# A change to a kernel

A Trainium2 kernel in raw Bass. Each change is traced through the code before it is run; then its result is given, and at the end why.

## The inputs

From the reference program:

~~~python
D_MODEL = 1024
BATCH = 1
SEQ = 256
DEPTH = 2
DEC_BATCH = 1
DEC_SEQ = 32
PAST_LEN = 256
CHUNK = 64
MIX_W = 256
N_BRANCH = 4
NORM_EPS = 1e-6
A_HEADS = 4
A_HEAD = 64
A_DECAY_LORA = 32
A_AAA_LORA = 32
A_GATE_LORA = 64
A_GN_EPS = 64e-5
A_SIZES = (MIX_W, MIX_W, MIX_W, A_DECAY_LORA, A_AAA_LORA, A_GATE_LORA)
A_PROJ = sum(A_SIZES)
B_HEADS = 4
B_HEAD = 64
B_IDX_HEADS = 4
B_IDX_DIM = 32
B_TOPK = 256
B_QBLOCK = 128
B_SIZES = (B_HEADS * B_HEAD, B_HEAD, B_HEAD, B_IDX_HEADS * B_IDX_DIM, B_IDX_DIM, B_IDX_HEADS)
B_PROJ = sum(B_SIZES)
C_GROUPS = 4
C_GROUP_W = MIX_W // C_GROUPS
C_WINDOWS = (2, 4, 8, 16)
C_STATE = max(C_WINDOWS) - 1
D_HEADS = 4
D_KV_HEADS = 2
D_GROUP = D_HEADS // D_KV_HEADS
D_HEAD = 64
WINDOW = 128
D_SIZES = (D_HEADS * D_HEAD, D_KV_HEADS * D_HEAD, D_KV_HEADS * D_HEAD)
D_PROJ = sum(D_SIZES)
GATE_PROJ = N_BRANCH * D_MODEL
TOP_SIZES = (A_PROJ, B_PROJ, MIX_W, D_PROJ, GATE_PROJ)
P_IN = sum(TOP_SIZES)
REL_BUCKETS = 32
REL_MAX_DIST = 128
~~~

The reference program's inputs, by name, type and shape:

~~~text
x_prompt: float32 [1, 256, 1024]
x_sample: float32 [1, 32, 1024]
state_a_shift: float32 [2, 1, 1, 896]
state_a_wkv: float32 [2, 1, 4, 64, 64]
cache_b_k: float32 [2, 1, 256, 64]
cache_b_v: float32 [2, 1, 256, 64]
cache_b_idx: float32 [2, 1, 256, 32]
state_c_pool: float32 [2, 1, 15, 256]
cache_d_k: float32 [2, 1, 128, 2, 64]
cache_d_v: float32 [2, 1, 128, 2, 64]
norm_mix: float32 [2, 1024]
w_in: float32 [2, 1024, 6308]
a_mu: float32 [2, 896]
a_w0: float32 [2, 256]
a_w2: float32 [2, 32, 256]
a_a0: float32 [2, 256]
a_a2: float32 [2, 32, 256]
a_g2: float32 [2, 64, 256]
a_kk: float32 [2, 4, 64]
a_ka: float32 [2, 4, 64]
a_rk: float32 [2, 4, 64]
a_ln_w: float32 [2, 4, 64]
a_ln_b: float32 [2, 4, 64]
b_qn: float32 [2, 64]
b_kn: float32 [2, 64]
c_w: float32 [2, 4, 64, 64]
c_scale: float32 [2, 256]
d_qn: float32 [2, 64]
d_kn: float32 [2, 64]
d_sink: float32 [2, 4]
rel_bias: float32 [32, 8]
w_branch: float32 [2, 4, 256, 1024]
w_out: float32 [2, 1024, 1024]
norm_ffn: float32 [2, 1024]
f_gate: float32 [1, 1024, 2816]
f_up: float32 [1, 1024, 2816]
f_down: float32 [1, 2816, 1024]
router: float32 [1, 1024, 8]
e_gate: float32 [1, 8, 1024, 3584]
e_up: float32 [1, 8, 1024, 3584]
e_down: float32 [1, 8, 3584, 1024]
~~~

## The kernel

This version passes the check below. Parts that the changes do not touch are left out, as marked.

~~~python
from contextlib import ExitStack
import numpy as np
import concourse.bass as bass
from concourse import mybir
F32 = mybir.dt.float32
F32R = mybir.dt.float32r
I32 = mybir.dt.int32
U32 = mybir.dt.uint32
ALU = mybir.AluOpType
ACT = mybir.ActivationFunctionType
AXX = mybir.AxisListType.X
P = 128
D = 1024
KD = D // P
TP, TS = 256, 32
T = TP + TS
# ... lines 17 to 19 left out
CST = 15
CHUNK = 64
BLK = [(0, 128), (128, 128), (256, 32)]
# ... lines 23 to 36 left out
ZC = CST + TP + CST + TS
# ... lines 38 to 56 left out
for _name, _n in (("ident", 128), ("mean_d", 128), ("sum64", 128), ("twice", 128), ("four", 128),
                  ("upper", 256), ("lower", 128), ("half", 2), ("adm", 384), ("win", 384),
                  ("reset", 288), ("cnt", 32), ("rw", 2), ("before", 128), ("flip", 128), ("ones", 128), ("iota", CAP)):
# ... lines 60 to 73 stand in the diff
        self.n = {}
    def __call__(self, name, k=1):
        self.n[name] = self.n.get(name, 0) + k
        return self.n[name]
def build(nc, a, o):
    with ExitStack() as ctx:
# ... lines 80 to 90 left out
        ps = ctx.enter_context(nc.psum_tensor("ps", [P, 8, 512], F32))
# ... lines 92 to 97 left out
        zq_ = sb("zq", 6 * T)
        zv_ = sb("zv", T)
        zi_ = sb("zi", T)
        zk_ = sb("zk", T)
# ... lines 102 to 120 left out
        with ExitStack() as mixers_only:
            m_, za_, zs_, ga_, arena, table, ar_, bt_, kt_, lw_, aa_, gg_, kk_, bonus_, t1_, yo_ = (
                mixers_only.enter_context(nc.sbuf_tensor(name, [P, cols], F32))
                for name, cols in (("m", KD * T), ("za", 7 * T), ("zs", 7 * T), ("gate_a", KD * T), ("arena", ARENA),
                                   ("rel_table", 8 * JW), ("ar", 4 * T), ("bt", 2 * T), ("kt", 2 * T),
                                   ("log_decay", 2 * T), ("rate_a", 2 * T), ("gate_g", 2 * T), ("kk", 2 * T),
                                   ("bonus", 2 * T), ("t1", 2 * T), ("y_a", 2 * T)))
        with ExitStack() as experts_only:
            with ExitStack() as same_place:
                unit6_r = same_place.enter_context(nc.sbuf_tensor("unit6_r", [P, UNIT], F32R))
                yhi = same_place.enter_context(nc.sbuf_tensor("y_hi", [P, D], F32R))
            (unit6, hg_tm, his_, hg_hi, hg_lo, htm_hi, htm_lo, ylo, G_, Sel, eh_hi, eh_lo, egate, eact, wcol, wslot,
             rall_) = (
                experts_only.enter_context(nc.sbuf_tensor(name, [P, cols], dt))
                for name, cols, dt in (
                    ("unit6", UNIT, F32), ("hg_tm", D, F32), ("unit_hi", HIS * UNIT, F32R), ("hg_hi", 2 * KD * CAP, F32R),
                    ("hg_lo", 2 * KD * CAP, F32R), ("h_tm_hi", 3 * D, F32R), ("h_tm_lo", 3 * D, F32R),
                    ("y_lo", D, F32R), ("G", 3 * CAP, F32R), ("Sel", T, F32R),
# ... lines 139 to 146 left out
        def room_of(kind, c):
            if kind == "down":
                return (4 + 3 * c) % 4
            return (({"gate": 0, "up": 1}[kind]) if c == 0 else 3 * c - 1 + (kind == "up")) % 4
# ... lines 151 to 155 left out
        zq = v3(zq_, 6, T)
        zv, zi, zk = zv_[:, :], zi_[:, :], zk_[:, :]
        zc = v3(zc_, 2, ZC)
        y = {0: v3(yo_, 2, T), 1: v3(kk_, 2, T), 2: v3(kk_, 2, T), 3: v3(aa_, 2, T)}
        oT = y[0]
# ... lines 161 to 164 left out
        log_w, rate, gate_g, kk, bonus, t1, bt, kt = (v3(t, 2, T) for t in (lw_, aa_, gg_, kk_, bonus_, t1_, bt_, kt_))
# ... lines 166 to 174 left out
        ident = c_("ident", 128)
# ... lines 176 to 184 left out
        at_ = cut((("lg", 1152), ("bm", 1152), ("PT", 1024), ("work", 288), ("kdup", T), ("kirep", T), ("vB", 192),
                   ("vD", 384), ("wi", 12), ("m8", 8), ("rstd", 6 * T)))
# ... lines 187 to 206 left out
        vB = at_("vB").rearrange("p (b v) -> p b v", b=3)
        vD = at_("vD").rearrange("p (b v) -> p b v", b=3)
# ... lines 209 to 244 left out
        def _(sp):
            def load(n, src):
                sp.dma_start(slot[:, n % RING], src).then_inc(s[f"ring_full_{n % RING}"], 16)
# ... lines 248 to 274 left out
            def load_unit(q, src):
                sp.dma_start(unit(q), src).then_inc(s[f"unit_full_{q % SLOTS}"], 16)
# ... lines 277 to 314 left out
        def _(pool):
# ... lines 316 to 321 left out
            for l in range(L):
# ... lines 323 to 333 left out
                if l:
                    def low(c, i):
                        for q, kind in enumerate(("gate", "up")):
# ... lines 337 to 359 left out
                pool.dma_start(o["ki"][l], zk[0:32]).then_inc(s["out_done"], 16)
                pool.dma_start(o["d_v"][l], zv).then_inc(s["out_done"], 16)
# ... lines 362 to 364 left out
                pool.dma_start(o["b_kv"][l], zq[:, 2]).then_inc(s["out_done"], 16)
                pool.dma_start(o["d_k"][l], zq[:, 5]).then_inc(s["out_done"], 16)
                pool.wait_ge(s["S_up"], 5 * (l + 1))
                for k, i in enumerate((4, 6)):
# ... lines 369 to 372 left out
        def _(pe):
# ... lines 374 to 381 left out
            def free_upto(first, l, k):
                to_mix = MIX - RING if l == L - 1 else MIX
                done = min(k // 3, to_mix) if freed[0] < to_mix else k // 3
                if done > freed[0]:
                    first.then_inc(s["mix_free" if freed[0] < to_mix else "chunk_free"], done - freed[0])
                    freed[0] = done
# ... lines 388 to 392 left out
            def col_tile(l, key, bank, signal, keep=0, h_waits=False):
                take(l, key)
                w = sheet(l, key).rearrange("p (k c) -> p k c", k=KD)
                src = m if key[0] == "out" else h
                for k in range(KD):
                    if h_waits:
                        pe.wait_ge(s["h_made"], n("h_made"))
                    i = mm(ps[:, bank, 0:T], w[:, k, :], src[:, k], start=(k == 0), stop=(k == KD - 1))
                    if k == 0:
                        free_upto(i, l, SHEET_AT[key] - keep)
                i.then_inc(s[signal], 1)
            def in_tiles(l, t0, t1):
                for t in range(t0, t1):
                    if t >= 2:
                        pe.wait_ge(s["in_made"], 18 * l + t - 1)
                    col_tile(l, ("in", t), t % 2, "in_full", h_waits=(t == 0))
            def gates_a(l, d0, d1):
                for d in range(d0, d1):
                    if d >= 2:
# ... lines 412 to 418 stand in the diff
                pe.wait_ge(s["lora_made"], n("lora_made"))
                pe.wait_ge(s["layer_in"], n("layer_in", 16 * 12))
                for j in range(2):
                    cj = slice(128 * j, 128 * j + 128)
                    mm(ps[:, 2 + j, 0:T], lora[0:32, cj], t1[0:32, 0], start=True, stop=True)
                    mm(ps[:, 4 + j, 0:T], lora[32:64, cj], zs[32:64, 6], start=True, stop=True)
                    i = mm(ps[:, 6 + j, 0:T], lora[64:128, cj], t1[64:128, 0], start=True, stop=True)
                i.then_inc(s["lora_full"], 1)
            def head_sums(src, bank, made, signal):
                if made:
                    pe.wait_ge(s[made], n(made))
                for j in range(2):
                    i = mm(ps[:, bank + j, 0:T], c_("sum64", 128), src[:, j], start=True, stop=True)
                i.then_inc(s[signal], 1)
# ... lines 433 to 437 left out
            def pool_products():
                pe.wait_ge(s["pooled"], n("pooled"))
                for j in range(2):
                    i = mm(ps[:, 2 + j, 0:ZC - CST], cw[:, 128 * j:128 * j + 128], pa[:, j, CST:ZC], start=True, stop=True)
# ... lines 442 to 453 stand in the diff
                pe.wait_ge(s["table_in"], 16 * 8)
                for hh in range(8):
                    if hh >= 4:
                        pe.wait_ge(s["flip_made"], hh - 3)
                    mm(ps[:, 2 + hh % 4, :], c_("flip", 128), T_rel[:, hh, :], start=True, stop=True) \
                        .then_inc(s["flip_full"], 1)
                pe.wait_ge(s["flip_made"], 8)
            def index_scores(b):
                t0, nt = BLK[b]
# ... lines 463 to 472 left out
            def logits(kind, b):
                t0, nt = BLK[b]
                nk = (128, 256)[b] if b < 2 else 0
                for hh in range(4):
                    j, par = hh // 2, hh % 2
                    r = slice(64 * par, 64 * par + 64)
                    q = zq[r, j + (0 if kind == "B" else 3), t0:t0 + nt]
                    k = kdup[r] if kind == "B" else zq[r, 5]
# ... lines 481 to 492 left out
            def turn_probs(kind, b):
                t0, nt = BLK[b]
                pe.wait_ge(s["prob_made"], n("prob_made"))
                for kb, (k0, nk) in enumerate(key_blocks(kind, b)):
                    for hh in range(4):
                        bank = 6 + kb if b < 2 else 6
                        c0 = 128 * hh if b < 2 else 128 * kb + 32 * hh
                        i = nc.tensor.transpose(ps[0:nk, bank, c0:c0 + nt], lg[0:nt, hh, k0:k0 + nk], ident[0:nt, 0:nt])
                i.then_inc(s["pt_full"], 1)
            def weighted(kind, b):
                t0, nt = BLK[b]
# ... lines 504 to 506 left out
                for hh in range(4):
                    j, par = hh // 2, hh % 2
                    for kb, (k0, nk) in enumerate(kbs):
                        new = b < 2 or kb == len(kbs) - 1
                        if kind == "B":
                            v = vB[0:nk, kb if b < 2 else 2] if new else vbc3[:, kb]
                        else:
                            v = (vD[0:nk, kb if b < 2 else 2] if new else dvc[:, :])[:, 64 * par:64 * par + 64]
                        i = mm(ps[64 * par:64 * par + 64, 2, nt * j:nt * j + nt], v, pt[0:nk, kb, hh, 0:nt],
# ... lines 516 to 522 stand in the diff
                        take(l, ("branch", br, d // 4))
                    take(l, key)
                    if done:
                        pe.wait_ge(s["sig_made"], 24 * l + done)
                w = sheet(l, key).rearrange("p (k c) -> p k c", k=KD)
                for k in range(k0, k1):
                    i = mm(ps[:, 0, 0:T], w[:, k, :], h[:, k], start=(k == 0), stop=(k == KD - 1))
                    if k == 0:
                        free_upto(i, l, SHEET_AT[key] - d % 4 - 1)
# ... lines 532 to 565 stand in the diff
                    else:
                        gate_part(l, br, last, 0, 4)
                        turn_probs(kind, b)
                        gate_part(l, br, last, 4, 8)
                    branch_part(l, br, last)
                    weighted(kind, b)
                pe.wait_ge(s["pv_read"], n("pv_read"))
            def out_tiles(l):
                pe.wait_ge(s["merged"], 32 * (l + 1))
                for d in range(KD):
                    if d >= 2:
                        pe.wait_ge(s["out_added"], KD * l + d - 1)
                    col_tile(l, ("out", d), d % 2, "out_full")
# ... lines 579 to 585 stand in the diff
                nch = nt // cs
                levels = 5 if cs == 64 else 4
                for bank, lhs in ((2, bt), (4, kt)):
# ... lines 589 to 599 left out
                for bank, (s0, s1) in ((2, (AR[:, :, 0], zs[:, 4:6])), (3, (bt, kt))):
                    for q, src in enumerate((s0, s1)):
                        for j in range(2):
                            i = nc.tensor.transpose(ps[0:nt, bank, 256 * q + 128 * j:256 * q + 128 * j + 128],
                                                    src[:, j, tk], ident)
# ... lines 605 to 618 left out
                        i = mm(ps[0:nt, 5, nt * hh:nt * hh + nt], BM[0:nt, hh, 0, 0:nt], LM[0:nt, hh, 0:nt],
                               start=True, stop=True)
                    i.then_inc(s["XY_full"], 1)
# ... lines 622 to 628 stand in the diff
                        pe.wait_ge(s["P_up"], n("P_up"))
                    for hh in range(4):
                        i = mm(ps[0:nt, 6, nt * hh:nt * hh + nt], LM[0:nt, hh, 0:nt], Pm[0:nt, hh, 0:nt],
# ... lines 632 to 639 left out
                for hh in range(4):
                    i = mm(ps[0:nt, 2, 128 * hh:128 * hh + 128], Pm[0:nt, hh, 0:nt],
# ... lines 642 to 648 stand in the diff
                pe.wait_ge(s["GH_up"], n("GH_up"))
                for j in range(2):
# ... lines 651 to 654 left out
                    i = mm(ps[:, 3, oc], ident, AR[:, j, 1, tk], start=False, stop=True)
                i.then_inc(s["QT_full"], 1)
# ... lines 657 to 663 stand in the diff
                        i = mm(ps[:, 4, 256 * c + 128 * j:256 * c + 128 * j + 128],
                               GM[0:nt, c, 0, 2 * j:2 * j + 2, :].rearrange("p h k -> p (h k)"),
# ... lines 666 to 671 left out
                for c in range(nch):
# ... lines 673 to 680 left out
                        i = mm(ps[:, 5, jc], AT[:, c, j, :], SS[:, si, j, :], start=False, stop=True)
                    i.then_inc(s["S_full"], 1)
# ... lines 683 to 689 stand in the diff
                        hh = 2 * j + par
                        out = ps[64 * par:64 * par + 64, 6, oc]
# ... lines 692 to 700 left out
            def dense():
# ... lines 702 to 719 left out
                def gu(c, i):
                    sheet_of("gate", c, i, 2 * (i % 2))
# ... lines 722 to 745 left out
            def experts():
                pe.wait_ge(s["router_in"], 16)
                for b, (t0, nt) in enumerate(BLK):
# ... lines 749 to 756 left out
                for b, (t0, nt) in enumerate(BLK):
                    for half in range(2):
                        for k in range(4):
                            i = nc.tensor.transpose(ps[0:nt, 1 + 2 * b + half, 128 * k:128 * k + 128],
                                                    h[:, 4 * half + k, t0:t0 + nt], ident)
                        i.then_inc(s["htm_full"], 1)
                pe.wait_ge(s["member_made"], 1)
                for b, (t0, nt) in enumerate(BLK):
                    for b2 in range(b + 1):
                        n2 = BLK[b2][1]
# ... lines 767 to 770 left out
                for b2 in range(3):
                    n2 = BLK[b2][1]
                    i = mm(ps[:, 0, 32:40], c_("ones", 128, n2), rmem[0:n2, b2], start=(b2 == 0), stop=(b2 == 2))
                i.then_inc(s["rank_full"], 1)
                def gather(w, bank):
                    for b, (t0, nt) in enumerate(BLK):
                        for src in (htm_hi, htm_lo):
                            i = mm(ps[0:CAP, bank, :], G[0:nt, b, :], src[0:nt, b, 512 * w:512 * w + 512],
                                   start=(b == 0 and src is htm_hi), stop=(b == 2 and src is htm_lo))
                    i.then_inc(s["hg_full"], 1)
                def turn_tokens(w, bank):
                    for k in range(4):
                        i = nc.tensor.transpose(ps[:, bank, CAP * k:CAP * k + CAP],
                                                hg_tm[0:CAP, 512 * w + 128 * k:512 * w + 128 * k + 128], ident[0:CAP, 0:CAP])
# ... lines 785 to 790 left out
                def select():
                    for b, (t0, nt) in enumerate(BLK):
                        nc.tensor.transpose(ps[0:CAP, 7, t0:t0 + nt], G32[0:nt, b, :], ident[0:nt, 0:nt])
                    for b, (t0, nt) in enumerate(BLK):
# ... lines 795 to 808 left out
                def turn(g0, g):
                    pe.wait_ge(s["eact_made"], g0 + g + 1)
                    for c in range(2):
                        i = nc.tensor.transpose(ps[:, 2, 128 * c:128 * c + CAP], eact[0:CAP, 128 * c:128 * c + 128],
                                                ident[0:CAP, 0:CAP])
# ... lines 814 to 831 left out
                def expert(it2, h, first, last):
# ... lines 833 to 839 left out
                    for j in range(PAIRS):
# ... lines 841 to 850 left out
                        if not first and 1 <= j <= 4:
# ... lines 852 to 855 left out
                        if j == 5:
                            if not first:
# ... lines 858 to 860 left out
                        if not last and 8 <= j <= 11:
                            w = j % 2
                            if j == 8:
                                pe.wait_ge(s["route_made"], it + h + 2)
                                if not first:
# ... lines 866 to 878 left out
                        if not first and 1 <= j <= 4:
# ... lines 880 to 919 left out
            for l in range(L):
# ... lines 921 to 932 left out
                head_sums(t1, 2, "kk_sq", "kk_full")
                in_tiles(l, 12, 15)
                head_sums(t1, 4, "rk_made", "rk_full")
# ... lines 936 to 938 left out
                qk_norm()
                gates_a(l, 2, 4)
# ... lines 941 to 957 stand in the diff
                norm_mean(6)
                if l == 0:
# ... lines 960 to 964 left out
        def _(act):
# ... lines 966 to 973 left out
            def in_tiles(l):
                dest = [za[:, t] for t in range(7)] + [zq[:, 0], zq[:, 1], zq[:, 2], zi, zk, None, None, zq[:, 3],
                                                      zq[:, 4], zq[:, 5], zv]
                for t in range(18):
                    act.wait_ge(s["in_full"], n("in_full"))
                    if dest[t] is not None:
                        fn(dest[t], ps[:, t % 2, 0:T], ACT.Copy).then_inc(s["in_made"], 1)
                    else:
                        fn(zc[:, t - 12, CP0:CP0 + TP], ps[:, t % 2, 0:TP], ACT.Copy)
                        fn(zc[:, t - 12, CS0:ZC], ps[:, t % 2, TP:T], ACT.Copy).then_inc(s["in_made"], 1)
# ... lines 984 to 992 left out
                fn(rstd, zq, ACT.Square).then_inc(s["qk_sq"], 1)
            def lora_in():
                act.wait_ge(s["zs_made"], n("zs_made"))
                fn(t1[0:32, 0], zs[0:32, 6], ACT.Tanh)
                fn(t1[64:128, 0], zs[64:128, 6], ACT.Sigmoid).then_inc(s["lora_made"], 1)
            def lora_out():
# ... lines 999 to 1003 left out
                fn(gate_g, ps[:, 6:8, 0:T], ACT.Copy).then_inc(s["lora_read"], 1)
                act.wait_ge(s["kk_raw"], n("kk_raw"))
                fn(t1, kk, ACT.Square).then_inc(s["kk_sq"], 1)
            def gates_a(d0, d1):
                for d in range(d0, d1):
                    act.wait_ge(s["ga_full"], n("ga_full"))
# ... lines 1010 to 1020 left out
                fn(rstd, rstd, ACT.Sqrt).then_inc(s["qk_rt"], 1)
            def prep():
# ... lines 1023 to 1030 stand in the diff
                act.wait_ge(s["idx_full"], n("idx_full"))
                fn(relu[0:nt, :, 0:nk], ps[0:nt, 2:6, 0:nk], ACT.Relu, scale=float(32 ** -0.5 * 0.5)) \
                    .then_inc(s["idx_read"], 1)
            def exps(kind, b):
                t0, nt = BLK[b]
                nk = (128, 256, 288 if kind == "B" else 160)[b]
                act.wait_ge(s["lg_made"], n("lg_made"))
                if kind == "D":
# ... lines 1039 to 1043 left out
            def turn_out(kind, b):
                t0, nt = BLK[b]
                act.wait_ge(s["pt_full"], n("pt_full"))
                if b < 2:
                    for kb in range(b + 1):
                        i = fn(PT[:, kb], ps[:, 6 + kb, :].rearrange("p (h q) -> p h q", h=4), ACT.Copy)
                else:
                    full = 2 if kind == "B" else 1
                    fn(at_("PT")[:, 0:128 * full], ps[:, 6, 0:128 * full], ACT.Copy)
                    i = fn(at_("PT")[0:TS, 128 * full:128 * full + 128], ps[0:TS, 6, 128 * full:128 * full + 128], ACT.Copy)
                i.then_inc(s["pt_made"], 1)
            def weighted_out(kind, b):
                t0, nt = BLK[b]
                act.wait_ge(s["pv_full"], n("pv_full"))
# ... lines 1058 to 1064 stand in the diff
                fn(sig2[:, done % 2], ps[:, 0, 0:T], ACT.Sigmoid).then_inc(s["sig_made"], 1)
            def attention(l):
                for kind, b, br, tiles, ahead in STEPS:
                    if ahead is not None:
                        index_relu(ahead)
                    sigmoid(l, br, tiles[0])
                    exps(kind, b)
                    if len(tiles) == 3:
                        sigmoid(l, br, tiles[1])
                    turn_out(kind, b)
                    sigmoid(l, br, tiles[-1])
                    weighted_out(kind, b)
            def rwkv_block(l, b):
                t0, nt = BLK[b]
                nch = 2 if nt == 128 else 1
                levels = 5 if nch == 2 else 4
                act.wait_ge(s["wT_full"], n("wT_full"))
                fn(AV[0:nt, :, 0, :], ps[0:nt, 2, 0:256].rearrange("p (h k) -> p h k", h=4), ACT.Copy)
                fn(TV[0:nt], ps[0:nt, 2, 256:512], ACT.Copy)
                for c in range(nch):
                    if nch == 2:
                        fn(Vm[0:nt, c], ps[0:nt, 2, 256:512], ACT.Copy, scale=c_("half", 1, nt, c))
                    else:
                        fn(Vm[0:nt, c], ps[0:nt, 2, 256:512], ACT.Copy)
                fn(TBK[0:nt], ps[0:nt, 3, :].rearrange("p (c k) -> p c k", c=2), ACT.Copy).then_inc(s["T_up"], 1)
                act.wait_ge(s["akv_full"], n("akv_full"))
                fn(AV[0:nt, :, 1, :], ps[0:nt, 7, 0:256].rearrange("p (h k) -> p h k", h=4), ACT.Copy) \
                    .then_inc(s["akv_up"], 1)
                for lv in range(1, levels):
                    act.wait_ge(s["XY_full"], n("XY_full"))
# ... lines 1095 to 1112 stand in the diff
            def head_norm():
                act.wait_ge(s["oc_made"], n("oc_made"))
                fn(t1, oT, ACT.Square).then_inc(s["oc_sq"], 1)
                act.wait_ge(s["var_eps"], n("var_eps"))
                fn(kk, kk, ACT.Sqrt).then_inc(s["gn_rt"], 1)
            def dense():
                def high(kind, c, i):
                    q = ("gate", "up", "down").index(kind)
                    fn(w_hi[:, room_of(kind, i)], slot[:, (MIX + i) % RING, q, :], ACT.Copy) \
# ... lines 1122 to 1128 left out
                def step(c, i, rounds=0, last=False):
                    high("up", c + 1, i + 1)
                    high("down", c, i)
                    if not last:
# ... lines 1133 to 1135 left out
                        high("gate", c + 2, i + 2)
                    silu(c + 1, i + 1)
                landed(0)
                high("gate", 0, 0)
                high("up", 0, 0)
                for k in range(KD):
                    act.wait_ge(s["h_made"], KD + k + 1)
                    fn(h_hi[:, k], h[:, k], ACT.Copy).then_inc(s["h_hi_made"], 1)
                landed(1)
                high("gate", 1, 1)
# ... lines 1146 to 1154 left out
            def experts():
                for b, (t0, nt) in enumerate(BLK):
                    for half in range(2):
                        act.wait_ge(s["htm_full"], 2 * b + half + 1)
                        fn(htm_hi[0:nt, b, 512 * half:512 * half + 512], ps[0:nt, 1 + 2 * b + half, :], ACT.Copy) \
# ... lines 1160 to 1162 left out
                fn(rtmp[0:TS, 2:3], rtmp[0:TS, 2:3], ACT.Exp).then_inc(s["top_exp"], 1)
                def gathered(number, w, bank):
                    act.wait_ge(s["hg_full"], number)
                    fn(hg_tm[0:CAP, 512 * w:512 * w + 512], ps[0:CAP, bank, :], ACT.Copy).then_inc(s["hgtm_made"], 1)
                def tokens_high(number, hp, w, bank):
                    act.wait_ge(s["hgT_full"], number)
                    fn(hg_hi[:, hp, 4 * w:4 * w + 4], ps[:, bank, :].rearrange("p (k c) -> p k c", k=4), ACT.Copy) \
                        .then_inc(s["hghi_made"], 1)
                def high(u0, f0, q):
                    act.wait_ge(s[f"unit_full_{q % SLOTS}"], f0 + 16 * (q // SLOTS + 1))
                    act.wait_ge(s["unit_done"], u0 + q + SLOTS - HIS + 1)
                    fn(unit_hi(q), unit(q), ACT.Copy).then_inc(s["uhi_made"], 1)
# ... lines 1175 to 1177 left out
                def turned_out(g0, g):
                    act.wait_ge(s["eT_full"], g0 + g + 1)
                    fn(eh_hi, ps[:, 2, 0:256].rearrange("p (b c) -> p b c", b=2), ACT.Copy).then_inc(s["eh_hi_made"], 1)
                def expert(it2, h, first, last):
# ... lines 1182 to 1184 left out
                    for j in range(PAIRS):
# ... lines 1186 to 1188 left out
                        if j == 0 and not first:
                            act.wait_ge(s["unit_done"], u0 + PER_EXPERT * h + 1 + SLOTS + 1)
                            act.wait_ge(s["sel_made"], it + h)
                            fn(yhi[0:CAP, :].rearrange("p (b c) -> p b c", b=2), ps[0:CAP, other:other + 2, :], ACT.Copy,
# ... lines 1193 to 1197 left out
                        if j == 5:
                            act.wait_ge(s["sel_full"], it + h + 1)
                            fn(wslot[0:CAP, 0:1], ps[0:CAP, 7, T:T + 1], ACT.Copy)
                            fn(Sel[0:CAP, :], ps[0:CAP, 7, 0:T], ACT.Copy).then_inc(s["sel_made"], 1)
# ... lines 1202 to 1235 left out
                for half in range(2):
                    fn(yhi[0:CAP, 512 * half:512 * half + 512], ps[0:CAP, 5 + half, :], ACT.Copy,
                       scale=wslot[0:CAP, 0:1]).then_inc(s["yhi_made"], 1)
            act.wait_ge(s["const_in"], 16)
            for l in range(L):
# ... lines 1241 to 1247 left out
                    act.wait_ge(s["const_rest_in"], 16)
                in_tiles(l)
# ... lines 1250 to 1264 stand in the diff
        def _(dve):
            n = Seen()
# ... lines 1267 to 1280 left out
            def time_shift(l):
# ... lines 1282 to 1284 left out
                for k, t in enumerate((TP - 1, T - 1)):
# ... lines 1286 to 1297 left out
            def rwkv_vectors(l):
# ... lines 1299 to 1310 left out
                for j in range(2):
                    i = v.scalar_tensor_tensor(t1[:, j], zs[:, j], pv_("a_rk", j), zs[:, 2 + j], ALU.mult, ALU.mult)
# ... lines 1313 to 1324 left out
            def qk_norm():
# ... lines 1326 to 1329 left out
                for t, gain in enumerate(("b_qn", "b_qn", "b_kn", "d_qn", "d_qn", "d_kn")):
                    r1 = 64 if t == 2 else P
                    i = v.scalar_tensor_tensor(zq[0:r1, t], zq[0:r1, t], pv_(gain, 0, 0, r1), rstd[0:r1, t], ALU.mult,
                                               ALU.mult)
                i.then_inc(s["qk_made"], 1)
            def pooling(l):
# ... lines 1336 to 1344 left out
                for r, buf in ((lo, pa), (hi, pb)):
                    first = buf[r, :, CST:CST + 16]
                    i = v.tensor_tensor(first, first, const[r, CC["cnt"]:CC["cnt"] + 32].rearrange("p (j t) -> p j t", j=2),
# ... lines 1348 to 1354 left out
            def pool_out():
                dve.wait_ge(s["pool_full"], n("pool_full"))
                for j in range(2):
                    v.tensor_scalar(y[2][:, j, 0:TP], ps[:, 2 + j, 0:TP], pv_("c_scale", j), None, ALU.mult)
                    i = v.tensor_scalar(y[2][:, j, TP:T], ps[:, 2 + j, CS0 - CST:ZC - CST], pv_("c_scale", j), None, ALU.mult)
# ... lines 1360 to 1368 stand in the diff
            def index_sums(b):
                t0, nt = BLK[b]
# ... lines 1371 to 1380 left out
            def choose(b, r0, r1):
                t0, nt = BLK[b]
# ... lines 1383 to 1389 left out
            def relation(kind, b):
                t0, nt = BLK[b]
# ... lines 1392 to 1394 left out
            def mask(kind, b):
                t0, nt = BLK[b]
# ... lines 1397 to 1404 left out
            def scores(kind, b):
                t0, nt = BLK[b]
                nk = (128, 256, 288 if kind == "B" else 160)[b]
                rel = relation(kind, b) if (kind, b) == ("D", 2) else bm[0:nt, :, 0:nk]
# ... lines 1409 to 1412 left out
                if kind == "D":
# ... lines 1414 to 1418 left out
            def probs(kind, b):
                t0, nt = BLK[b]
                nk = (128, 256, 288 if kind == "B" else 160)[b]
                dve.wait_ge(s["exp_made"], n("exp_made"))
                if kind == "D":
# ... lines 1424 to 1427 left out
            def attention(l):
                mask("D", 0)
                for i, (kind, b, br, tiles, ahead) in enumerate(STEPS):
                    scores(kind, b)
                    merge(l, br, tiles[0], tiles[0] + 1)
                    if ahead is not None:
                        index_sums(ahead)
                    probs(kind, b)
                    if ahead is not None:
                        choose(ahead, 0, 4)
                    if len(tiles) == 3:
                        merge(l, br, tiles[1], tiles[1] + 1)
                    if ahead is not None:
                        choose(ahead, 4, 9)
                    if i < 5:
                        mask(*STEPS[i + 1][0:2])
# ... lines 1444 to 1452 stand in the diff
                        g, bank = sig2[:, k % 2], 1
                    if br == 2:
                        v.tensor_tensor(m[:, d], g, ps[:, bank, 0:T], ALU.mult).then_inc(s["merged"], 1)
                    else:
                        then(v.tensor_tensor(g, g, ps[:, bank, 0:T], ALU.mult))
                        v.tensor_tensor(m[:, d], m[:, d], g, ALU.add).then_inc(s["merged"], 1)
            def rwkv_block(l, b):
                t0, nt = BLK[b]
# ... lines 1461 to 1480 left out
                v.tensor_tensor(Pm[0:nt, :, 0:nt], BM[0:nt, :, 0, 0:nt],
                                ident[0:nt, 0:nt].unsqueeze(1).to_broadcast([nt, 4, nt]), ALU.add).then_inc(s["P_up"], 1)
                n("P_up")
                for lv in range(1, levels + 1):
# ... lines 1485 to 1488 left out
                    v.tensor_tensor(Pm[0:nt, :, 0:nt], Pm[0:nt, :, 0:nt],
                                    ps[0:nt, 6, 0:4 * nt].rearrange("p (h t) -> p h t", h=4), ALU.add) \
# ... lines 1491 to 1497 stand in the diff
                        i = v.tensor_scalar(GM[0:nt, c], GH[0:nt], c_("half", 1, nt, c), None, ALU.mult)
# ... lines 1499 to 1505 stand in the diff
                                ident.unsqueeze(1).to_broadcast([P, 2 * nch, P]), ALU.add).then_inc(s["AT_up"], 1)
                for c in range(nch):
# ... lines 1508 to 1510 left out
                    for j in range(2):
                        i = v.scalar_tensor_tensor(SS[:, so, j, :], ps[:, 5, 128 * j:128 * j + 128], W[:, j, te:te + 1],
# ... lines 1513 to 1519 stand in the diff
                dve.wait_ge(s["var_full"], n("var_full"))
                v.tensor_scalar(kk, ps[:, 4:6, 0:T], 1.0 / HD, GN_EPS, ALU.mult, ALU.add).then_inc(s["var_eps"], 1)
                then(v.tensor_tensor(oT, oT, gate_g, ALU.mult))
                dve.wait_ge(s["gn_rt"], n("gn_rt"))
                then(v.reciprocal(kk, kk))
                then(v.tensor_tensor(oT, oT, kk, ALU.mult))
                v.tensor_tensor(oT, oT, bonus, ALU.add).then_inc(s["y_0_made"], 1)
# ... lines 1527 to 1530 left out
            def dense():
# ... lines 1532 to 1545 left out
                def add(c, first):
                    for d in range(KD):
                        dve.wait_ge(s["down_full"], KD * c + d + 1)
                        if not first:
# ... lines 1550 to 1565 left out
            def routing():
                rows = [(b, nt) for b, (_, nt) in enumerate(BLK)]
# ... lines 1568 to 1570 left out
                then(v.tensor_copy(rl[0:TS, 2], r3[0:TS, 2]))
# ... lines 1572 to 1605 left out
            def weights_and_passes():
                rows = [(b, nt) for b, (_, nt) in enumerate(BLK)]
# ... lines 1608 to 1635 left out
            def experts():
                routing()
                def route(e):
                    for b, (t0, nt) in enumerate(BLK):
# ... lines 1640 to 1642 left out
                def slot_weights(e):
                    for b, (t0, nt) in enumerate(BLK):
# ... lines 1645 to 1665 left out
                def expert(it2, h, first, last):
# ... lines 1667 to 1669 left out
                    for j in range(PAIRS):
# ... lines 1671 to 1673 left out
                        if j == 0 and not first:
# ... lines 1675 to 1680 left out
                        if not first and 1 <= j <= 4:
# ... lines 1682 to 1693 left out
                        if not first and 1 <= j <= 4:
# ... lines 1695 to 1733 left out
            for l in range(L):
# ... lines 1735 to 1743 left out
                time_shift(l)
                rwkv_vectors(l)
# ... lines 1746 to 1755 stand in the diff
                then(i)
# ... lines 1757 to 1763 stand in the diff
                    dense()
                else:
                    experts()
def constants():
# ... lines 1768 to 1773 left out
    put("ident", i == j)
    put("mean_d", np.full((P, P), 1.0 / D))
# ... lines 1776 to 1809 left out
def kernel(**inputs):
# ... lines 1811 to 1827 left out
    for l in range(L):
        w = f["w_in"][l]
        tiles = {}
        for t in range(11):
            tiles[t] = w[:, P * t:P * t + P]
        tiles[11] = np.zeros((D, P), np.float32)
        tiles[11][:, 0:36] = w[:, 1408:1444]
        for t in range(2):
            tiles[12 + t] = w[:, 1444 + P * t:1444 + P * t + P]
        wq = w[:, 1700:1956][:, dperm]
        tiles[14], tiles[15] = wq[:, 0:128], wq[:, 128:256]
        tiles[16], tiles[17] = w[:, 1956:2084], w[:, 2084:2212]
        for n, key in enumerate(SHEETS):
            if key[0] == "in":
                mix[l, n] = cols(tiles[key[1]])[0]
            elif key[0] == "gate":
                c0 = 2212 + D * key[1] + P * key[2]
                mix[l, n] = cols(w[:, c0:c0 + P])[0]
            elif key[0] == "branch":
# ... lines 1847 to 1854 left out
    def swiglu(g, u, dn):
        c = g.shape[1] // P
        return np.stack([cols(g), cols(u), dn.reshape(c, P, D)], 2)
# ... lines 1858 to 1860 left out
    dn = f["e_down"][0].reshape(NE, PAIRS, 2, P, D).transpose(0, 1, 3, 2, 4).reshape(NE, PAIRS, 1, P, UNIT)
# ... lines 1862 to 1903 left out
    yt = R["yT"].reshape(P, KD, T).transpose(2, 1, 0).reshape(T, D)
    out = [yt[None, :TP], yt[None, TP:]]
    for k in range(2):
# ... lines 1907 to 1919 left out
        else:
            dk = np.concatenate([R["d_k_old"].transpose(0, 2, 1)[:, TS:], dk], 1)
            dv = np.concatenate([R["d_v_old"][:, TS:], dv], 1)
# ... lines 1923 to 1925 left out
~~~

## The check

Each version is built for the chip and then run in the instruction-level simulator with its race detector on. The run must end, and the outputs must be finite and agree with the reference within bounds. A version can fail by a data race, a semaphore race, a deadlock, NaN or inf, wrong values, a read of memory that it has not written, or a refusal by the build. The simulator fills memory that was never written with NaN and refuses most reads of bytes that still belong to an earlier tile. The race detector takes semaphore waits and drains, with what follows from them, as order. Queue order serves between TensorE's matmuls and transposes, except in the row-tile case below; on another engine it does not order a compute instruction's write after an earlier compute instruction's read, whatever the distance. It also counts as data races, when nothing orders them, two engines on one PSUM bank and 32-partition quadrant, reads included; two matmuls from different row tiles of one tiling mode into one bank and quadrant; and two Pool instructions in which different Q7 cores both read or both write the same 16 partitions, the cores being counted from each operand's start partition. A wait on an engine's compute instruction covers its earlier compute instructions. Most reads of SBUF or PSUM bytes last written under another tensor's name are refused, padding included.

## Change 1, to the kernel above

~~~diff
--- before.py
+++ after.py
@@ -60,14 +60,16 @@
     CC[_name] = _at
     _at += _n
 NCC = _at
-SHEETS = [("in", t) for t in range(18)] + [("gate", 0, d) for d in range(KD)]
-for _i in (2, 3, 1):
+ORDER = (2, 0, 3, 1)
+LAST = ORDER[3]
+SHEETS = [("in", t) for t in range(18)] + [("gate", LAST, d) for d in range(KD)]
+for _i in ORDER[0:3]:
     for _half in range(2):
         SHEETS += [("branch", _i, _half)] + [("gate", _i, d) for d in range(4 * _half, 4 * _half + 4)]
-SHEETS += [("branch", 0, 0), ("branch", 0, 1)] + [("out", d) for d in range(KD)]
+SHEETS += [("branch", LAST, 0), ("branch", LAST, 1)] + [("out", d) for d in range(KD)]
 SHEET_AT = {k: n for n, k in enumerate(SHEETS)}
 assert len(SHEETS) == 3 * MIX
-STEPS = [("D", 0, 2, (0, 1, 2), None), ("D", 1, 2, (3, 4, 5), None), ("D", 2, 2, (6, 7), 0),
+STEPS = [("D", 0, 0, (0, 1, 2), None), ("D", 1, 0, (3, 4, 5), None), ("D", 2, 0, (6, 7), 0),
          ("B", 0, 3, (0, 1, 2), 1), ("B", 1, 3, (3, 4, 5), 2), ("B", 2, 3, (6, 7), None)]
 class Seen:
     def __init__(self):
@@ -412,7 +414,7 @@
                         pe.wait_ge(s["ga_made"], KD * l + d - 1)
                     else:
                         pe.wait_ge(s["in_made"], 18 * l + 17 + d)
-                    col_tile(l, ("gate", 0, d), d % 2, "ga_full")
+                    col_tile(l, ("gate", LAST, d), d % 2, "ga_full")
                 if d1 == KD:
                     pe.wait_ge(s["ga_made"], KD * l + KD)
             def lora_products():
@@ -442,12 +444,14 @@
                 i.then_inc(s["pool_full"], 1)
             def attn_prep():
                 pe.wait_ge(s["qk_made"], n("qk_made"))
-                pe.wait_ge(s["y_2_made"], n("y_2_made"))
                 mm(ps[:, 2, 0:T], c_("twice", 128, 64), zq[0:64, 2], start=True, stop=True)
                 mm(ps[:, 3, 0:T], c_("four", 128, 32), zk[0:32], start=True, stop=True)
                 for b, (t0, nt) in enumerate(BLK):
-                    for q, src in enumerate((zq[:, 2], zv, zk)):
-                        i = nc.tensor.transpose(ps[0:nt, 4 + q, 128 * b:128 * b + 128], src[:, t0:t0 + nt], ident)
+                    for bank, src in ((6, zq[:, 2]), (7, zv)):
+                        nc.tensor.transpose(ps[0:nt, bank, 128 * b:128 * b + 128], src[:, t0:t0 + nt], ident)
+                pe.wait_ge(s["var_eps"], n("var_eps"))
+                for b, (t0, nt) in enumerate(BLK):
+                    i = nc.tensor.transpose(ps[0:nt, 4, 128 * b:128 * b + 128], zk[:, t0:t0 + nt], ident)
                 i.then_inc(s["prep_full"], 1)
                 pe.wait_ge(s["prep_made"], n("prep_made", 2))
             def flip_table():
@@ -516,7 +520,7 @@
                                start=(kb == 0), stop=(kb == len(kbs) - 1))
                 i.then_inc(s["pv_full"], 1)
             def gate_part(l, br, d, k0, k1):
-                done = KD * (2, 3, 1).index(br) + d
+                done = KD * ORDER.index(br) + d
                 key = ("gate", br, d)
                 if k0 == 0:
                     if d % 4 == 0:
@@ -532,34 +536,41 @@
                 if k1 == KD:
                     i.then_inc(s["g_full"], 1)
             def branch_part(l, br, d):
-                done = KD * (2, 3, 1, 0).index(br) + d
-                if br == 0:
+                done = KD * ORDER.index(br) + d
+                if br == 2 and d == 0:
+                    pe.wait_ge(s["y_2_made"], n("y_2_made"))
+                if br == 0 and d == 0:
+                    pe.wait_ge(s["y_0_made"], n("y_0_made"))
+                if br == LAST:
                     if d % 4 == 0:
                         take(l, ("branch", br, d // 4))
                     pe.wait_ge(s["merged"], 32 * l + done - (d > 0))
                 elif done:
                     pe.wait_ge(s["merged"], 32 * l + done)
                 w = sheet(l, ("branch", br, d // 4)).rearrange("p (d k c) -> p d k c", d=4, k=2)
-                bank = d % 2 if br == 0 else 1
+                bank = d % 2 if br == LAST else 1
                 for k in range(2):
                     i = mm(ps[:, bank, 0:T], w[:, d % 4, k, :], y[br][:, k], start=(k == 0), stop=(k == 1))
                 i.then_inc(s["br_full"], 1)
             def attention(l):
                 for i, (kind, b, br, tiles, ahead) in enumerate(STEPS):
                     first, last = tiles[0], tiles[-1]
-                    gate_part(l, br, first, 0, 2)
+                    gate_part(l, br, first, 4 if i == 0 else 0, 4 if i == 0 else 2)
                     if i:
                         pe.wait_ge(s["pv_read"], n("pv_read"))
                     if ahead is not None:
                         index_scores(ahead)
-                    gate_part(l, br, first, 2, 5)
+                    gate_part(l, br, first, 4 if i == 0 else 2, 5)
                     if ahead is not None:
                         pe.wait_ge(s["idx_read"], n("idx_read"))
                     logits(kind, b)
                     gate_part(l, br, first, 5, 8)
-                    branch_part(l, br, first)
+                    if i:
+                        branch_part(l, br, first)
                     if len(tiles) == 3:
                         gate_part(l, br, tiles[1], 0, 8)
+                        if i == 0:
+                            branch_part(l, br, first)
                         branch_part(l, br, tiles[1])
                         turn_probs(kind, b)
                         gate_part(l, br, last, 0, 8)
@@ -579,7 +590,7 @@
             def rwkv_block(l, b):
                 tiles = (3 * b, 3 * b + 1, 3 * b + 2)[:3 if b < 2 else 2]
                 def fill(q, k0, k1):
-                    gate_part(l, 1, tiles[q], k0, k1)
+                    gate_part(l, 2, tiles[q], k0, k1)
                 t0, nt = BLK[b]
                 tk = slice(t0, t0 + nt)
                 cs = min(CHUNK, nt)
@@ -622,7 +633,7 @@
                 square(1)
                 for lv in range(1, levels + 1):
                     if lv == 3:
-                        branch_part(l, 1, tiles[0])
+                        branch_part(l, 2, tiles[0])
                     fill(0 if lv < 3 else 1, *((4, 6), (6, 8), (0, 2), (2, 4), (4, 6))[lv - 1])
                     pe.wait_ge(s["Y_up"], n("Y_up"))
                     if lv > 1:
@@ -642,7 +653,7 @@
                            AV[0:nt, hh].rearrange("p c k -> p (c k)"), start=True, stop=True)
                 i.then_inc(s["GH_full"], 1)
                 if b < 2:
-                    branch_part(l, 1, tiles[1])
+                    branch_part(l, 2, tiles[1])
                     fill(2, 0, 2)
                 else:
                     fill(1, 6, 8)
@@ -657,7 +668,7 @@
                 if b < 2:
                     fill(2, 2, 4)
                 else:
-                    branch_part(l, 1, tiles[1])
+                    branch_part(l, 2, tiles[1])
                 pe.wait_ge(s["GM_up"], n("GM_up"))
                 for c in range(nch):
                     for j in range(2):
@@ -683,7 +694,7 @@
                     if b < 2 and c == 0:
                         fill(2, 6, 8)
                 if b < 2:
-                    branch_part(l, 1, tiles[2])
+                    branch_part(l, 2, tiles[2])
                 for j in range(2):
                     oc = slice(nt * j, nt * j + nt)
                     for par in range(2):
@@ -941,17 +952,17 @@
                 pe.wait_ge(s["qk_read"], n("qk_read"))
                 pool_products()
                 gates_a(l, 4, 8)
+                for b in range(3):
+                    rwkv_block(l, b)
+                head_sums(oT, 2, None, "mu_full")
+                gate_part(l, 0, 0, 0, 4)
+                head_sums(t1, 4, "oc_sq", "var_full")
                 attn_prep()
                 if l == 0:
                     flip_table()
                 attention(l)
-                for b in range(3):
-                    rwkv_block(l, b)
-                head_sums(oT, 2, None, "mu_full")
-                head_sums(t1, 4, "oc_sq", "var_full")
-                pe.wait_ge(s["y_0_made"], n("y_0_made"))
                 for d in range(KD):
-                    branch_part(l, 0, d)
+                    branch_part(l, LAST, d)
                 out_tiles(l)
                 mm(ps[:, 7, 0:1], ident, const[:, 0:1], start=True, stop=True) \
                     .then_inc(s["chunk_free" if l == L - 1 else "mix_free"], MIX - freed[0])
@@ -1023,8 +1034,8 @@
                 act.wait_ge(s["prep_full"], n("prep_full"))
                 fn(kdup, ps[:, 2, 0:T], ACT.Copy)
                 fn(kirep, ps[:, 3, 0:T], ACT.Copy)
-                fn(vB[:, 0:2], ps[:, 4, 0:256].rearrange("p (b k) -> p b k", b=2)[:, :, 64:128], ACT.Copy)
-                fn(vB[0:TS, 2], ps[0:TS, 4, 256 + 64:256 + 128], ACT.Copy).then_inc(s["prep_made"], 1)
+                fn(vB[:, 0:2], ps[:, 6, 0:256].rearrange("p (b k) -> p b k", b=2)[:, :, 64:128], ACT.Copy)
+                fn(vB[0:TS, 2], ps[0:TS, 6, 256 + 64:256 + 128], ACT.Copy).then_inc(s["prep_made"], 1)
             def index_relu(b):
                 t0, nt = BLK[b]
                 nk = (128, 256, 288)[b]
@@ -1058,7 +1069,7 @@
                 fn(y[1 if kind == "B" else 3][:, :, t0:t0 + nt], ps[:, 2, 0:2 * nt].rearrange("p (j t) -> p j t", j=2),
                    ACT.Copy).then_inc(s["pv_read"], 1)
             def sigmoid(l, br, d):
-                done = KD * (2, 3, 1).index(br) + d
+                done = KD * ORDER.index(br) + d
                 act.wait_ge(s["g_full"], n("g_full"))
                 if done >= 2:
                     act.wait_ge(s["merged"], 32 * l + done - 1)
@@ -1095,18 +1106,18 @@
                     fn(BM[0:nt, :, 0, 0:nt], ps[0:nt, 4, 0:4 * nt].rearrange("p (h t) -> p h t", h=4), ACT.Copy) \
                         .then_inc(s["X_up"], 1)
                     if lv == 2:
-                        sigmoid(l, 1, 3 * b)
+                        sigmoid(l, 2, 3 * b)
                 n("XY_full")
                 if b < 2:
-                    sigmoid(l, 1, 3 * b + 1)
+                    sigmoid(l, 2, 3 * b + 1)
                 act.wait_ge(s["GH_full"], n("GH_full"))
                 fn(GH[0:nt], ps[0:nt, 2, :].rearrange("p (h g k) -> p g h k", h=4, g=2), ACT.Copy).then_inc(s["GH_up"], 1)
                 if b == 2:
-                    sigmoid(l, 1, 3 * b + 1)
+                    sigmoid(l, 2, 3 * b + 1)
                 act.wait_ge(s["QT_full"], n("QT_full"))
                 fn(QT[:, :, 0:nt], ps[:, 3, 0:2 * nt].rearrange("p (j t) -> p j t", j=2), ACT.Copy).then_inc(s["QT_up"], 1)
                 if b < 2:
-                    sigmoid(l, 1, 3 * b + 2)
+                    sigmoid(l, 2, 3 * b + 2)
                 act.wait_ge(s["O_full"], n("O_full"))
                 fn(oT[:, :, t0:t0 + nt], ps[:, 6, 0:2 * nt].rearrange("p (j t) -> p j t", j=2), ACT.Copy) \
                     .then_inc(s["O_up"], 1)
@@ -1250,15 +1261,15 @@
                 gates_a(0, 2)
                 qk_root()
                 gates_a(2, 8)
+                for b in range(3):
+                    rwkv_block(l, b)
+                head_norm()
                 prep()
                 if l == 0:
                     for hh in range(8):
                         act.wait_ge(s["flip_full"], hh + 1)
                         fn(T_rel[:, hh, :], ps[:, 2 + hh % 4, :], ACT.Copy).then_inc(s["flip_made"], 1)
                 attention(l)
-                for b in range(3):
-                    rwkv_block(l, b)
-                head_norm()
                 norm("out_added", KD * l + 1, 1)
                 dense() if l == 0 else experts()
         @block.vector
@@ -1360,9 +1371,9 @@
                 i.then_inc(s["y_2_made"], 1)
             def prep():
                 dve.wait_ge(s["prep_full"], n("prep_full"))
-                zk3 = ps[:, 6, 0:384].rearrange("p (b k) -> p b k", b=3)
-                v.tensor_copy(vD[:, 0:2], ps[:, 5, 0:256].rearrange("p (b k) -> p b k", b=2))
-                v.tensor_copy(vD[0:TS, 2], ps[0:TS, 5, 256:384])
+                zk3 = ps[:, 4, 0:384].rearrange("p (b k) -> p b k", b=3)
+                v.tensor_copy(vD[:, 0:2], ps[:, 7, 0:256].rearrange("p (b k) -> p b k", b=2))
+                v.tensor_copy(vD[0:TS, 2], ps[0:TS, 7, 256:384])
                 v.tensor_copy(wi[:, 0:2], zk3[:, 0:2, 32:36])
                 v.tensor_copy(wi[0:TS, 2], zk3[0:TS, 2, 32:36]).then_inc(s["prep_made"], 1)
                 dve.wait_ge(s["prep_made"], n("prep_made", 2))
@@ -1444,9 +1455,9 @@
                     merge(l, br, tiles[-1], tiles[-1] + 1)
             def merge(l, br, d0, d1):
                 for d in range(d0, d1):
-                    k = KD * (2, 3, 1, 0).index(br) + d
+                    k = KD * ORDER.index(br) + d
                     dve.wait_ge(s["br_full"], n("br_full"))
-                    if br == 0:
+                    if br == LAST:
                         g, bank = gate_a[:, d], d % 2
                     else:
                         dve.wait_ge(s["sig_made"], n("sig_made"))
@@ -1491,7 +1502,7 @@
                         .then_inc(s["P_up"], 1)
                     n("P_up")
                     if lv == 3:
-                        merge(l, 1, 3 * b, 3 * b + 1)
+                        merge(l, 2, 3 * b, 3 * b + 1)
                 dve.wait_ge(s["GH_up"], n("GH_up"))
                 for c in range(nch):
                     if nch == 2:
@@ -1499,7 +1510,7 @@
                     else:
                         i = v.tensor_copy(GM[0:nt, c], GH[0:nt])
                 i.then_inc(s["GM_up"], 1)
-                merge(l, 1, 3 * b + 1, 3 * b + 2)
+                merge(l, 2, 3 * b + 1, 3 * b + 2)
                 dve.wait_ge(s["AT_full"], n("AT_full"))
                 v.tensor_tensor(AT[:, 0:nch].rearrange("p c j k -> p (c j) k"),
                                 ps[:, 4, 0:256 * nch].rearrange("p (c k) -> p c k", c=2 * nch),
@@ -1513,7 +1524,7 @@
                                                    c_("sum64", 128), ALU.mult, ALU.mult)
                     i.then_inc(s["S_up"], 1)
                 if b < 2:
-                    merge(l, 1, 3 * b + 2, 3 * b + 3)
+                    merge(l, 2, 3 * b + 2, 3 * b + 3)
             def head_norm():
                 dve.wait_ge(s["mu_full"], n("mu_full"))
                 v.scalar_tensor_tensor(oT, ps[:, 2:4, 0:T], -1.0 / HD, oT, ALU.mult, ALU.add).then_inc(s["oc_made"], 1)
@@ -1746,10 +1757,6 @@
                 pooling(l)
                 qk_norm()
                 pool_out()
-                prep()
-                if l == 0:
-                    dve.wait_ge(s["flip_made"], 8)
-                attention(l)
                 for j in range(2):
                     v.scalar_tensor_tensor(bonus[:, j], bonus[:, j], pv_("a_ln_b", j), gate_g[:, j], ALU.add, ALU.mult)
                     i = v.tensor_scalar(gate_g[:, j], gate_g[:, j], pv_("a_ln_w", j), None, ALU.mult)
@@ -1757,7 +1764,11 @@
                 for b in range(3):
                     rwkv_block(l, b)
                 head_norm()
-                merge(l, 0, 0, 8)
+                prep()
+                if l == 0:
+                    dve.wait_ge(s["flip_made"], 8)
+                attention(l)
+                merge(l, LAST, 0, 8)
                 add_out()
                 norm("norm_ffn", 6)
                 if l == 0:
~~~

### Trace

1. Hunks in order.
- ORDER = (2, 0, 3, 1) and LAST = 1 set the sheet order. STEPS gives the D steps branch 0.
- `gates_a` takes gate sheets of LAST.
- `attn_prep`: the `y_2_made` wait goes. `zq[:, 2]` and `zv` are turned into banks 6 and 7, and `zk` into bank 4 after a `var_eps` wait.
- `gate_part`, `branch_part`: `done` comes from ORDER. The waits on `y_2_made` and `y_0_made` move to d == 0 of branches 2 and 0.
- PE `attention`: step 0 starts at k = 4, and its first branch product comes later.
- `rwkv_block`: fillers and products use branch 2.
- PE main: rwkv blocks, head sums and a half gate come before `attn_prep` and `attention`. The tail uses LAST.
- ACT `prep` reads bank 6, `sigmoid` uses ORDER, and rwkv uses branch 2. The main order changes alike.
- DVE `prep` reads banks 7 and 4, `merge` uses ORDER, and `prep` and `attention` follow `head_norm`.

2. Sheets. After 18 input sheets and 8 gates of branch 1, the list has branch/gate halves for 2, 0, 3, then branch 1, then out. PE takes them in that order: `gates_a`, rwkv with `gate_part(l, 2, ...)`, then `gate_part(l, 0, 0, 0, 4)`, D steps, B steps, `branch_part(l, LAST, d)`. The total is 18 + 8 + 30 + 2 + 8 = 66, as before. The host fills gate sheets from key[1], so it follows the list. This matches.

3. Does step 0 lose a product? `gate_part(l, 0, 0, 0, 4)` issues k = 0..3 in bank 0. Then 4..4 is empty, 4..5 gives k = 4, and 5..8 gives 5, 6, 7 with `g_full`. All eight occur once, with start at k = 0 and stop at k = 7.

4. Can the delayed product deadlock? For l = 0, step 0: gate d = 1 waits `sig_made` 9. ACT gives that in `sigmoid(l, 0, 0)`, which waits merged 7, already reached in rwkv. Then `branch_part` d = 0 waits merged 8 and d = 1 waits merged 9. DVE runs `scores`, then `merge` of d = 0, which gives 9 without needing `probs`. ACT `exps` needs `lg_made` from `scores`, and `logits` precede both products. Everything advances. A middle trip, B step 0, has done = 16 and waits merged 16, which the D merges supply. The last, branch 1, starts at done = 24.

5. y buffers. `y[1]` and `y[2]` are both `kk_`. `pool_out` writes `y[2]`, and branch 2 reads it in rwkv after `y_2_made`. `head_norm` then writes `kk` after `var_full`, which follows all eight products on the PE queue. ACT writes `y[1]` in B `weighted_out` after `pv_full`; PE had waited `y_0_made`, which covers DVE's last read of `kk`. `y[3]` is `aa_`, written by D steps after rwkv. No overlap in time survives here. Branch 2 still writes `m` first (`if br == 2`), so `m` is initialised.

6. Banks in `attn_prep`. Banks 2 and 3 hold mu sums, read by DVE before `oc_made`; ACT squares after that and PE waits `oc_sq`. That chain releases 2 and 3. Bank 4 is read by DVE into `kk` with `var_eps`, which PE waits for before the `zk` transposes. Bank 6 last held O, read by ACT with `O_up`, and ACT passes that point before its `oc_sq` signal, so the same wait covers it. Bank 7 held akv, read by ACT earlier still. The new readers match the new banks: V of B from 6, vD from 7, wi from 4. PE then waits `prep_made` twice.

7. Arena. Attention views share `arena`; the rwkv views' definitions are left out. DVE `mask` and `prep` write after `prep_full`, which follows PE's rwkv reads. ACT `prep` waits the same, and PE had waited `var_eps`, which covers DVE. At rwkv's start, DVE's `then(i)` on gate_g appears to stand between `qk_norm` and `rwkv_block`. The definition of `then` is left out.

8. What did the removed `pe.wait_ge(s["y_2_made"], n("y_2_made"))` protect? `pool_products` writes `ps[:, 2 + j, 0:ZC - CST]`, banks 2 and 3. DVE `pool_out` reads `ps[:, 2 + j, ...]` after `pool_full` and then posts `y_2_made`. In the old order, PE's next writes to banks 2 and 3 were in `attn_prep`, behind this wait. In the new order they are in `rwkv_block(l, 0)`: `for bank, lhs in ((2, bt), (4, kt))`.

9. Which PE wait between `pool_products` and that loop covers `pool_out`? `gates_a(l, 4, 8)` uses banks 0 and 1 and waits `ga_made`, an ACT signal. ACT's `qk_root` precedes it, and its input from DVE belongs to `qk_norm`, which DVE runs before `pool_out`. So `ga_made` says nothing about `pool_out`. `qk_read` and `pooled` are waited before the pool products exist. The printed head of `rwkv_block` has no wait: tiles, fill, t0, tk, cs, nch, levels, then the bank loop. `fill` for branch 2, d = 0 has done = 0, so even the `sig_made` wait is skipped.

10. The relocated wait is in `branch_part` for br == 2, d == 0. The first caller is `if lv == 3: branch_part(l, 2, tiles[0])`, after the products of banks 2 to 5, after the transposes `ps[0:nt, bank, ...]` into banks 2 and 3, and after squarings. It protects the read of `y[2]`, not the first overwrite of bank 2.

11. Could the loop's left-out lines, 589 to 599, contain a wait? They are unseen. The old order needed nothing there for the first block: `pv_read` at the end of `attention` had released bank 2. A wait for DVE's masked results would naturally follow the loop's products, too late for the first write. The distance through 32 gate matmuls orders nothing, since PE and DVE are separate queues. The Trainium skill's PSUM page calls a TensorE write and a VectorE read on one bank and quadrant at once a collision that hardware does not arbitrate.

12. Forecast. Counts, sheets, attention banks and y buffers close. The riskiest access is rwkv's first product into bank 2 against `pool_out`'s read, and no printed line orders it. The pair exists on each layer, and the detector judges by waits, so it should be reported ahead of any value error. The only doubt is a wait in the left-out lines. The forecast is a data race on PSUM bank 2 or 3 in the first rwkv block.

Verdict before the run: it fails with a data race (chance of passing: 27 in 100).

### Result

The version failed with a data race.

~~~text
PsumBankConflict: PSUM bank conflict (core 0): PE WRITE(ps) and the earlier DVE READ(ps) both use PSUM bank 2, partitions 0-31, and nothing orders them: the earlier instruction is DVE instruction #64 and engine PE is only synchronized with DVE instructions through #55.
Prior Instruction I-16725 : DVE TensorScalarPtr out=[dt.float32@kk_set+256:[[576, 128], [1, 32]]] in=[dt.float32@ps_set+1295:[[4096, 128], [1, 32]], dt.float32@pvec_set+37:[[43, 128], [1, 1]]] op0=AluOpType.mult reverse0=False op1=AluOpType.bypass reverse1=False apply_transpose=False is_tensor_scalar_addr=False is_scalar_tensor_tensor=False is_tensor_tensor_scan=False negate_second_output=False 
Current Instruction I-3593 :  PE Matmult wait:S[ga_made]>=8 out=[dt.float32@ps_set+1024:[[4096, 128], [1, 256]]] in=[dt.float32@ar_set:[[1152, 64], [288, 2], [1, 128]], dt.float32@bt_set:[[576, 64], [1, 128]]] start_tensor_calc=True stop_tensor_calc=True tile_size=(64, 128) tile_position=(0, 0) 
~~~

## Trying a fix

Steps 8 to 10 found it. The message's DVE #64 reads `ps_set+1295`, 271 words into bank 2, which is `pool_out`'s second read at j = 0, while the PE matmul writing `ps_set+1024` is synchronized only through #55. A wait on `y_2_made` must precede `rwkv_block`.

~~~diff
--- before.py
+++ after.py
@@ -538,6 +538,4 @@
             def branch_part(l, br, d):
                 done = KD * ORDER.index(br) + d
-                if br == 2 and d == 0:
-                    pe.wait_ge(s["y_2_made"], n("y_2_made"))
                 if br == 0 and d == 0:
                     pe.wait_ge(s["y_0_made"], n("y_0_made"))
@@ -953,4 +951,5 @@
                 pool_products()
                 gates_a(l, 4, 8)
+                pe.wait_ge(s["y_2_made"], n("y_2_made"))
                 for b in range(3):
                     rwkv_block(l, b)
~~~

`y_2_made` is posted on the last read of `pool_out`, so the moved wait covers banks 2 and 3 and the later read of `y[2]`. `n` still counts it once per layer, and `pool_out` itself waits only for `pool_full`, issued earlier, behind `qk_norm`, whose `qk_full` and `qk_rt` need nothing that PE issues after the moved wait, so no cycle arises. The moved wait also covers DVE's earlier `rstd` reads. The remaining risk is a second fault in arena views or output waits on left-out lines; printed counts and banks close, so passing is likely. Chance of passing: 83 in 100.

The patched version passed the check.

The run confirms that one wait, moved ahead of the blocks, clears the report and that no second fault shows under the check; the patched version was not run on a chip. The patch cures the fault and keeps the new order. It gives up any overlap of `pool_out` with the start of `rwkv_block(l, 0)`, but the first bank 2 product needs that order. The added and deleted lines were tested only together.

## Why change 1 failed

The rule that decides the case is in the check: two engines on one PSUM bank and 32-partition quadrant need order between them, reads included. The Trainium skill's PSUM page gives the same limit for the hardware. Before the change, the `y_2_made` wait in `attn_prep` also released banks 2 and 3. On a chip the results could be spoiled by a collision or by overwritten pool products; whether the two accesses meet in time there was not tested.

The trace in hindsight. Steps 8 to 10 decided it, and they hold. Step 6 miscounts a wait: at the end of `attn_prep` PE waits on `prep_made` once, for two increments, and nothing in the failure turns on it. Step 11 left open a wait in the left-out lines 589 to 599; the result settles that none orders the reported write. Step 7 rested on left-out arena views and on `then`; the failing run does not settle those, while the pass of the patched version shows no fault there under the check.

To carry over. When a reorder moves a semaphore wait to the consumer of the produced data, check whether the old wait also released memory, such as a PSUM bank that another engine reads. Then find the first access that now reuses that memory, and see that the moved wait or other order still puts it after the earlier accesses it conflicts with.
